# A change to a kernel

A Trainium2 kernel in Tile. Each change is traced through the code before it is run; then its result is given, and at the end why.

## The reference

~~~python
import jax, jax.numpy as jnp
from jax import lax
import numpy as np
D_MODEL = 1024
BATCH = 1
SEQ = 256
DEPTH = 1
POOL_WIDTH = D_MODEL // 2
POOL_WINDOWS = (2, 4, 8, 16)
N_POOL_GROUPS = len(POOL_WINDOWS)
POOL_GROUP = POOL_WIDTH // N_POOL_GROUPS
N_HEADS = 8
HEAD_DIM = 64
ATTN_WIDTH = N_HEADS * HEAD_DIM
MOBA_BLOCK = 256
MOBA_TOPK = 3
Q_CHUNK = 32
D_FF = 4 * D_MODEL
N_BRANCHES = 2
IN_WIDTH = POOL_WIDTH + 3 * ATTN_WIDTH + N_BRANCHES * D_MODEL
EPS = 1e-6
NEG = -1e30
kernel_name = "hybrid_pool_moba_gated_block"
def rmsnorm(x, g):
    xf = x.astype(jnp.float32)
    y = xf * lax.rsqrt(jnp.mean(xf * xf, axis=-1, keepdims=True) + EPS) * g.astype(jnp.float32)
    return y.astype(x.dtype)
def alibi_slopes(n_heads):
    return jnp.asarray(2.0 ** (-8.0 * np.arange(1, n_heads + 1) / n_heads), dtype=jnp.float32)
def pool_mixer(p, pool_w, pool_scale):
    pf = p.astype(jnp.float32)
    B, S, _ = pf.shape
    cs = jnp.concatenate([jnp.zeros_like(pf[:, :1]), jnp.cumsum(pf, axis=1)], axis=1)
    t = jnp.arange(S)
    outs = []
    for g, w in enumerate(POOL_WINDOWS):
        sl = slice(g * POOL_GROUP, (g + 1) * POOL_GROUP)
        lo = jnp.maximum(t + 1 - w, 0)
        win_sum = cs[:, 1:, sl] - cs[:, lo, sl]
        count = jnp.minimum(t + 1, w).astype(jnp.float32)[None, :, None]
        outs.append(win_sum / count - pf[:, :, sl])
    y = jnp.stack(outs, axis=2)
    y = jnp.einsum('bsgc,gcd->bsgd', y, pool_w.astype(jnp.float32))
    y = y.reshape(B, S, POOL_WIDTH) * pool_scale.astype(jnp.float32)
    return y.astype(p.dtype)
def moba_attention(q, k, v):
    B, S, H, Dh = q.shape
    nb = -(-S // MOBA_BLOCK)
    s_pad = nb * MOBA_BLOCK
    qf = q.transpose(0, 2, 1, 3).astype(jnp.float32) * (HEAD_DIM ** -0.5)
    pad = ((0, 0), (0, 0), (0, s_pad - S), (0, 0))
    kf = jnp.pad(k.transpose(0, 2, 1, 3).astype(jnp.float32), pad)
    vf = jnp.pad(v.transpose(0, 2, 1, 3).astype(jnp.float32), pad)
    kb = kf.reshape(B, H, nb, MOBA_BLOCK, Dh)
    vb = vf.reshape(B, H, nb, MOBA_BLOCK, Dh)
    slope = alibi_slopes(H)[None, :, None, None]
    t = jnp.arange(S)
    qblk = t // MOBA_BLOCK
    k_sel = min(MOBA_TOPK, nb - 1)
    if k_sel > 0:
        kmean = jnp.mean(kb, axis=3)
        gate = jnp.einsum('bhsd,bhnd->bhsn', qf, kmean)
        past = jnp.arange(nb)[None, :] < qblk[:, None]
        gate = jnp.where(past[None, None], gate, NEG)
        _, sel = lax.top_k(gate, k_sel)
    else:
        sel = jnp.zeros((B, H, S, 0), dtype=jnp.int32)
    n_chunks = S // Q_CHUNK
    q_c = qf.reshape(B, H, n_chunks, Q_CHUNK, Dh).transpose(2, 0, 1, 3, 4)
    sel_c = sel.reshape(B, H, n_chunks, Q_CHUNK, k_sel).transpose(2, 0, 1, 3, 4)
    bi = jnp.arange(B)[:, None, None]
    hi = jnp.arange(H)[None, :, None]
    kpos_in = jnp.arange(MOBA_BLOCK)
    def chunk_attn(args):
        c, qc, selc = args
        tq = c * Q_CHUNK + jnp.arange(Q_CHUNK)
        own = (c * Q_CHUNK) // MOBA_BLOCK
        k_own = lax.dynamic_slice_in_dim(kf, own * MOBA_BLOCK, MOBA_BLOCK, axis=2)
        v_own = lax.dynamic_slice_in_dim(vf, own * MOBA_BLOCK, MOBA_BLOCK, axis=2)
        ks = own * MOBA_BLOCK + kpos_in
        dist = (tq[:, None] - ks[None, :]).astype(jnp.float32)
        s_own = jnp.einsum('bhqd,bhkd->bhqk', qc, k_own) - slope * dist[None, None]
        s_own = jnp.where((ks[None, :] <= tq[:, None])[None, None], s_own, NEG)
        scores = [s_own]
        idxs = []
        for j in range(k_sel):
            idx = selc[..., j]
            kg = kb[bi, hi, idx]
            kpos = idx[..., None] * MOBA_BLOCK + kpos_in
            d = (tq[None, None, :, None] - kpos).astype(jnp.float32)
            s = jnp.einsum('bhqd,bhqkd->bhqk', qc, kg) - slope * d
            s = jnp.where((idx < own)[..., None], s, NEG)
            scores.append(s)
            idxs.append(idx)
        p = jax.nn.softmax(jnp.concatenate(scores, axis=-1), axis=-1)
        out = jnp.einsum('bhqk,bhkd->bhqd', p[..., :MOBA_BLOCK], v_own)
        for j, idx in enumerate(idxs):
            vg = vb[bi, hi, idx]
            pj = p[..., (j + 1) * MOBA_BLOCK:(j + 2) * MOBA_BLOCK]
            out = out + jnp.einsum('bhqk,bhqkd->bhqd', pj, vg)
        return out
    out = lax.map(chunk_attn, (jnp.arange(n_chunks), q_c, sel_c))
    out = out.transpose(1, 0, 3, 2, 4).reshape(B, S, H * Dh)
    return out.astype(q.dtype)
def setup_inputs(seed: int = 0) -> dict:
    key = jax.random.key(seed)
    ks = jax.random.split(key, 16)
    f32 = jnp.float32
    def nrm(k, shape, fan_in):
        return jax.random.normal(k, shape, f32) * (fan_in ** -0.5)
    def gain(k, shape):
        return 1.0 + 0.02 * jax.random.normal(k, shape, f32)
    L = DEPTH
    return {
        "x": jax.random.normal(ks[0], (BATCH, SEQ, D_MODEL), f32),
        "norm_mix_pre": gain(ks[1], (L, D_MODEL)),
        "w_in": nrm(ks[2], (L, D_MODEL, IN_WIDTH), D_MODEL),
        "b_gate": 0.01 * jax.random.normal(ks[3], (L, N_BRANCHES * D_MODEL), f32),
        "pool_w": nrm(ks[4], (L, N_POOL_GROUPS, POOL_GROUP, POOL_GROUP), POOL_GROUP),
        "pool_scale": gain(ks[5], (L, POOL_WIDTH)),
        "w_branch_pool": nrm(ks[6], (L, POOL_WIDTH, D_MODEL), POOL_WIDTH),
        "w_branch_attn": nrm(ks[7], (L, ATTN_WIDTH, D_MODEL), ATTN_WIDTH),
        "w_out": nrm(ks[8], (L, D_MODEL, D_MODEL), D_MODEL),
        "norm_mix_post": gain(ks[9], (L, D_MODEL)),
        "norm_mlp_pre": gain(ks[10], (L, D_MODEL)),
        "w_up": nrm(ks[11], (L, D_MODEL, D_FF), D_MODEL),
        "w_down": nrm(ks[12], (L, D_FF, D_MODEL), D_FF),
        "norm_mlp_post": gain(ks[13], (L, D_MODEL)),
    }
def reference(x, norm_mix_pre, w_in, b_gate, pool_w, pool_scale, w_branch_pool, w_branch_attn, w_out,
              norm_mix_post, norm_mlp_pre, w_up, w_down, norm_mlp_post):
    B, S, _ = x.shape
    h = x
    o_q = POOL_WIDTH
    o_k = o_q + ATTN_WIDTH
    o_v = o_k + ATTN_WIDTH
    o_g = o_v + ATTN_WIDTH
    for l in range(DEPTH):
        u = rmsnorm(h, norm_mix_pre[l])
        z = u @ w_in[l]
        p = z[..., :o_q]
        q = z[..., o_q:o_k].reshape(B, S, N_HEADS, HEAD_DIM)
        k = z[..., o_k:o_v].reshape(B, S, N_HEADS, HEAD_DIM)
        v = z[..., o_v:o_g].reshape(B, S, N_HEADS, HEAD_DIM)
        g = z[..., o_g:] + b_gate[l]
        g_pool, g_attn = g[..., :D_MODEL], g[..., D_MODEL:]
        y_pool = pool_mixer(p, pool_w[l], pool_scale[l]) @ w_branch_pool[l]
        y_attn = moba_attention(q, k, v) @ w_branch_attn[l]
        m = jax.nn.sigmoid(g_pool) * y_pool + jax.nn.sigmoid(g_attn) * y_attn
        h = h + rmsnorm(m @ w_out[l], norm_mix_post[l])
        u2 = rmsnorm(h, norm_mlp_pre[l])
        a = jnp.square(jax.nn.relu(u2 @ w_up[l]))
        h = h + rmsnorm(a @ w_down[l], norm_mlp_post[l])
    return h
_drawn_inputs = setup_inputs
def setup_inputs(seed=0):
    import zlib
    import numpy as np
    out = dict(_drawn_inputs(seed))
    spreads = {}
    factors = {'norm_mix_pre': 3.095,
     'b_gate': 23.742,
     'pool_scale': 10.784,
     'norm_mix_post': 10.387,
     'norm_mlp_pre': 44.023,
     'norm_mlp_post': 54.194}
    for name, (base, spread) in spreads.items():
        noise = np.random.default_rng([zlib.crc32(name.encode()), seed]).standard_normal(out[name].shape)
        drawn = base * np.exp(spread * noise) if base else spread * noise
        out[name] = __import__('jax').numpy.asarray(drawn.astype(out[name].dtype))
    for name, factor in factors.items():
        out[name] = (out[name] * factor).astype(out[name].dtype)
    return out
~~~

## The kernel

This version passes the check below.

~~~python
from contextlib import ExitStack
import concourse.bass as bass
import concourse.tile as tile
from concourse import mybir
from concourse.masks import make_identity
from concourse._compat import with_exitstack
F32 = mybir.dt.float32
F32R = mybir.dt.float32r
BF16 = mybir.dt.bfloat16
AF = mybir.ActivationFunctionType
ALU = mybir.AluOpType
AX = mybir.AxisListType
ENG = mybir.EngineType
P = 128
D = 1024
S = 256
NT = S // P
KD = D // P
H = 8
DH = 64
PW = 512
AW = 512
NG = 4
DFF = 4096
EPS = 1e-6
QSCALE = DH ** -0.5
MASKED = -1e33
@with_exitstack
def hybrid_block(ctx: ExitStack, tc: tile.TileContext, x, norm_mix_pre, w_in, b_gate, pool_w, pool_scale,
                 w_branch_pool, w_branch_attn, w_out, norm_mix_post, norm_mlp_pre, w_up, w_down,
                 norm_mlp_post, out):
    nc = tc.nc
    ctx.enter_context(tc.manual_schedule(engines={ENG.PE, ENG.Activation, ENG.DVE, ENG.SP, ENG.Pool}))
    const = ctx.enter_context(tc.tile_pool(name="const", bufs=1))
    act = ctx.enter_context(tc.tile_pool(name="act", bufs=1))
    wraw = ctx.enter_context(tc.tile_pool(name="wraw", bufs=3))
    wspl = ctx.enter_context(tc.tile_pool(name="wspl", bufs=4))
    junk = ctx.enter_context(tc.tile_pool(name="junk", bufs=1))
    small = ctx.enter_context(tc.tile_pool(name="small", bufs=2))
    psum = ctx.enter_context(tc.tile_pool(name="psum", bufs=8, space=bass.MemoryType.PSUM))
    def bank(name):
        return psum.tile([P, 512], F32, tag="bank", name=name)
    mix = ExitStack()
    mixer = mix.enter_context(tc.tile_pool(name="mixer", bufs=1))
    fill = nc.const_aps.tensor(1.0, [P, P], BF16)
    busy = bank("busy")
    def keep_busy(n):
        for _ in range(n):
            nc.tensor.matmul(busy[:, 0:P], fill, fill, start=True, stop=True)
    keep_busy(24)
    eps = const.tile([P, 1], F32, name="eps")
    nc.vector.memset(eps, EPS)
    warm = const.tile([P, 1], F32, name="warm")
    nc.scalar.activation(warm, eps, AF.Sqrt)
    ident = const.tile([P, P], F32, name="ident")
    make_identity(nc, ident)
    class Block:
        def __init__(self, w, k0, nk, c0, n, name, by=None):
            self.w, self.k0, self.nk, self.c0, self.n, self.name, self.by = w, k0, nk, c0, n, name, by or nk
        def load(self, k=0):
            if k == 0:
                self.raw = wraw.tile([P, self.nk, self.n], F32, tag="raw", name=self.name + "_r")
            r0 = (self.k0 + k) * P
            nc.sync.dma_start(self.raw[:, k:k + self.by, :], self.w[
                r0:r0 + self.by * P, self.c0:self.c0 + self.n].rearrange("(k p) c -> p k c", p=P))
        def allot(self):
            self.hi = wspl.tile([P, self.nk, self.n], F32R, tag="hi", name=self.name + "_h")
            self.lo = wspl.tile([P, self.nk, self.n], F32R, tag="lo", name=self.name + "_l")
        def split_hi(self, k=0):
            s = slice(k, k + self.by)
            nc.scalar.activation(self.hi[:, s, :], self.raw[:, s, :], AF.Copy)
        def split_lo(self, eng, k=0, c=slice(None)):
            s = slice(k, k + self.by)
            eng.tensor_tensor(self.lo[:, s, c], self.raw[:, s, c], self.hi[:, s, c].bitcast(F32), ALU.subtract)
        def split(self, shared):
            self.allot()
            for k in range(0, self.nk, self.by):
                self.split_piece(k, shared)
        def split_piece(self, k, shared):
            self.split_hi(k)
            if shared:
                self.share_lo(k)
            else:
                self.split_lo(nc.vector, k)
        def share_lo(self, k):
            cut = self.n * 11 // 16
            self.split_lo(nc.vector, k, slice(0, cut))
            self.split_lo(nc.gpsimd, k, slice(cut, self.n))
        def load_all(self):
            for k in range(0, self.nk, self.by):
                self.load(k)
    NCH = DFF // 512
    order = []
    def group(w, c0, n, rows, name, by=None):
        nk = 2048 // n
        g = [Block(w, k0, nk, c0, n, f"{name}_{k0}", by) for k0 in range(rows.start, rows.stop, nk)]
        order.extend(g)
        return g
    all_k = range(0, KD)
    bv = [Block(w_in[0], k0, 4, PW + 2 * AW, 512, f"v_{k0}", by=1) for k0 in (0, 4)]
    bq = group(w_in[0], PW, 512, all_k, "q", by=2)
    bk = group(w_in[0], PW + AW, 512, all_k, "k")
    bp = group(w_in[0], 0, 512, all_k, "p")
    bg = [group(w_in[0], PW + 3 * AW + 512 * i, 512, all_k, f"g{i}") for i in range(4)]
    bb = [group(w[0], c * 512, 512, range(0, 4), f"b{n}{c}")
          for c in range(2) for n, w in (("p", w_branch_pool), ("a", w_branch_attn))]
    bo = group(w_out[0], 0, D, all_k, "o")
    bu, bd = [None] * NCH, [None] * NCH
    for j in (0, 1):
        bu[j] = group(w_up[0], j * 512, 512, all_k, f"up{j}")
    for j in range(NCH):
        bd[j] = group(w_down[0], 0, D, range(4 * j, 4 * j + 4), f"dn{j}")
        if j + 2 < NCH:
            bu[j + 2] = group(w_up[0], (j + 2) * 512, 512, all_k, f"up{j + 2}")
    done = [0, 0]
    shared = [b for g in bb + bg[0:3] + [bq, bp, bo, bu[0], bu[1]] for b in g]
    def load_next():
        if done[0] < len(order):
            order[done[0]].load_all()
            done[0] += 1
    def next_block():
        done[1] += 1
        return order[done[1] - 1]
    def split_next(n=1):
        for _ in range(n):
            if done[1] < len(order):
                b = next_block()
                b.split(b in shared)
                load_next()
    x_sb = act.tile([P, NT, D], F32, name="x_sb")
    def load_x(t, n):
        c = slice(n * 512, (n + 1) * 512)
        nc.sync.dma_start(x_sb[:, t, c], x[0, t * P:(t + 1) * P, c])
    class Columns:
        def __init__(self, name, parts, tag):
            self.name, self.parts = name, parts
            self.n = sum(n for _, n in parts)
            self.row = mixer.tile([self.n, P], F32, tag=tag, name=name + "_row")
            self.col = const.tile([P, self.n], F32, name=name + "_col")
        def load(self):
            at = 0
            for src, n in self.parts:
                nc.sync.dma_start(self.row[at:at + n, :], src[0].rearrange("(k p) -> k p", p=P))
                at += n
        def turn(self):
            ps = bank(self.name + "_ps")
            nc.tensor.transpose(ps[:, 0:self.n], self.row, ident[0:self.n, 0:self.n])
            nc.vector.tensor_copy(self.col, ps[:, 0:self.n])
        def __getitem__(self, k):
            return self.col[:, k:k + 1]
    g_mix = Columns("g_mix", [(norm_mix_pre, KD)], "oTh")
    others = Columns("others", [(norm_mlp_pre, KD), (pool_scale, NG), (b_gate, 16)], "oTl")
    G_MLP, P_SCALE, B_GATE = 0, KD, KD + NG
    def load_v(k):
        bv[k // 4].load(k % 4)
    load_x(0, 0)
    g_mix.load()
    load_v(0)
    load_v(1)
    load_x(1, 0)
    load_v(2)
    load_x(0, 1)
    load_v(3)
    load_x(1, 1)
    for k in range(4, KD):
        load_v(k)
    load_next()
    others.load()
    dist = const.tile([P, 384], F32, name="dist")
    nc.gpsimd.iota(dist[:, 0:256], pattern=[[1, 256]], base=-P, channel_multiplier=-1,
                   allow_small_or_imprecise_dtypes=True)
    nc.gpsimd.iota(dist[:, 256:384], pattern=[[1, P]], base=0, channel_multiplier=-1,
                   allow_small_or_imprecise_dtypes=True)
    nc.gpsimd.affine_select(out=dist[:, 0:256], in_=dist[:, 0:256], compare_op=ALU.is_ge, fill=MASKED,
                            base=P, pattern=[[-1, 256]], channel_multiplier=1)
    nc.gpsimd.affine_select(out=dist[:, 256:384], in_=dist[:, 256:384], compare_op=ALU.is_ge, fill=MASKED,
                            base=0, pattern=[[-1, P]], channel_multiplier=1)
    def mm3(ps, whl, rhl, start, stop, last=0):
        (wh, wl), (rh, rl) = whl, rhl
        second, third = ((wh, rl), (wl, rh)) if last == 0 else ((wl, rh), (wh, rl))
        nc.tensor.matmul(ps, wh, rh, start=start, stop=False, skip_group_check=True)
        nc.tensor.matmul(ps, *second, start=False, stop=False, skip_group_check=True)
        nc.tensor.matmul(ps, *third, start=False, stop=stop, skip_group_check=True)
    def mm3_wide(pss, xhl, whl, start, stop):
        (xh, xl), (wh, wl) = xhl, whl
        for n, ps in enumerate(pss):
            c = slice(n * 512, (n + 1) * 512)
            nc.tensor.matmul(ps, xh, wh[:, c], start=start, stop=False, skip_group_check=True)
            nc.tensor.matmul(ps, xh, wl[:, c], start=False, stop=False, skip_group_check=True)
        for n, ps in enumerate(pss):
            c = slice(n * 512, (n + 1) * 512)
            nc.tensor.matmul(ps, xl, wh[:, c], start=False, stop=stop, skip_group_check=True)
    def tokens(hl, k, t):
        c = slice(t * P, (t + 1) * P)
        return hl[0][:, k, c], hl[1][:, k, c]
    def wide(blocks, k):
        b = blocks[k // 2]
        return b.hi[:, k % 2, :], b.lo[:, k % 2, :]
    def narrow(blocks, k, c=slice(0, 512)):
        b = blocks[k // 4]
        return b.hi[:, k % 4, c], b.lo[:, k % 4, c]
    def placed(pool, blocks, tag, name, at, room=128):
        t = pool.tile([P, blocks * S + room], F32R, tag=tag, name=name)
        return t[:, at:at + blocks * S].rearrange("p (k s) -> p k s", k=blocks)
    def two(ps):
        return ps.rearrange("p (n s) -> p n s", n=2)
    def halves():
        return [(n, slice(n * 512, (n + 1) * 512)) for n in range(2)]
    def sumsq_act(src, ss, scale=1.0):
        o = junk.tile([P, 512], BF16, name="scr_a")[:, 0:src.shape[1]]
        nc.scalar.activation(o, src, AF.Square, scale=scale, accum_out=ss)
    def sumsq_dve(src, ss):
        o = junk.tile([P, 512], BF16, name="scr_v")[:, 0:src.shape[1]]
        nc.vector.scalar_tensor_tensor(o, src, 1.0, src, op0=ALU.mult, op1=ALU.mult, accum_out=ss)
    def sumsq(src, ss):
        sumsq_act(src[:, 0:512], ss[:, 0:1])
        sumsq_act(src[:, 512:768], ss[:, 1:2])
        sumsq_dve(src[:, 768:D], ss[:, 2:3])
    def rstd(ss, rr):
        m = small.tile([P, 1], F32, name="m")
        nc.vector.tensor_scalar(m, ss[:, 0:1], ss[:, 1:2], ss[:, 2:3], op0=ALU.add, op1=ALU.add)
        yield
        sq = small.tile([P, 1], F32, name="sq")
        nc.scalar.activation(sq, m, AF.Sqrt, bias=eps, scale=1.0 / D)
        v = small.tile([P, 1], F32, name="v")
        nc.vector.tensor_scalar(v, m, -0.5 / D, -0.5 * EPS, op0=ALU.mult, op1=ALU.add)
        yield
        r = small.tile([P, 1], F32, name="r")
        nc.vector.reciprocal(r, sq)
        a = small.tile([P, 1], F32, name="nwt")
        nc.vector.scalar_tensor_tensor(a, r, r, v, op0=ALU.mult, op1=ALU.mult)
        nc.vector.scalar_tensor_tensor(rr, a, 1.5, r, op0=ALU.add, op1=ALU.mult)
        yield
    def run(chain):
        for _ in chain:
            pass
    def turn(src, k4, name):
        ps = bank(name)
        for j in range(4):
            nc.tensor.transpose(ps[:, j * P:(j + 1) * P], src[:, (4 * k4 + j) * P:(4 * k4 + j + 1) * P], ident)
        return ps
    def scaled_parts(hl, k, t, ps, gain):
        c = slice(t * P, (t + 1) * P)
        v = ps[:, (k % 4) * P:(k % 4 + 1) * P]
        hi, lo = hl[0][:, k, c], hl[1][:, k, c]
        nc.scalar.activation(hi, v, AF.Copy, scale=gain)
        nc.vector.scalar_tensor_tensor(lo, v, gain, hi.bitcast(F32), op0=ALU.mult, op1=ALU.subtract)
    crossed = [0, 4, 1, 5, 2, 6, 3, 7]
    def turned_parts(hl, t, ps, g):
        for k in crossed:
            scaled_parts(hl, k, t, ps[k // 4], g(k))
    def parts(hi, lo, v):
        nc.scalar.activation(hi, v, AF.Copy)
        nc.vector.tensor_tensor(lo, v, hi.bitcast(F32), ALU.subtract)
    v_sb = mixer.tile([P, NT, AW], F32, name="v_sb")
    u = tuple(placed(act, KD, f"uT_{i}", f"u{i}", 112) for i in "hl")
    rr = [const.tile([P, 1], F32, name=f"rr{t}") for t in range(NT)]
    def norm_x(t):
        ss = small.tile([P, 3], F32, name="ss")
        sumsq(x_sb[:, t, :], ss)
        yield
        yield from rstd(ss, rr[t])
    def u_parts(k, t):
        scaled_parts(u, k, t, xT[t, k // 4], g_mix[k])
    vps = [bank(f"v_ps{t}") for t in range(NT)]
    def v_rows(t, k, last=0):
        mm3(vps[t], tokens(u, k, t), narrow(bv, k), k == 0, k == KD - 1, last)
    for b in bv:
        b.allot()
    xT = {}
    def turn_x(t, n):
        xT[t, n] = turn(x_sb[:, t, :], n, f"x_ps{t}{n}")
    def split_v(k):
        bv[k // 4].split_piece(k % 4, True)
    g_mix.turn()
    turn_x(0, 0)
    keep_busy(9)
    nc.vector.tensor_copy(bv[0].hi[:, 0, :], bv[0].raw[:, 0, :])
    u_parts(0, 0)
    bv[0].share_lo(0)
    v_rows(0, 0, last=1)
    u_parts(1, 0)
    turn_x(1, 0)
    split_v(1)
    v_rows(0, 1)
    u_parts(0, 1)
    v_rows(1, 0)
    turn_x(0, 1)
    u_parts(1, 1)
    v_rows(1, 1)
    for k in range(2, KD):
        if k == 3:
            turn_x(1, 1)
        split_v(k)
        for t in range(NT):
            u_parts(k, t)
            v_rows(t, k)
        if k == 3:
            load_next()
    for b in bq:
        b.allot()
    bq[0].split_piece(0, True)
    done[1] += 2
    bq[0].split_piece(2, True)
    bq[1].split_piece(0, True)
    bq[1].split_piece(2, True)
    load_next()
    load_next()
    others.turn()
    pw = const.tile([P, NG, P], F32, name="pw")
    nc.sync.dma_start(pw, pool_w[0].rearrange("g c d -> c g d"))
    spread = mixer.tile([P, S], F32, tag="pt0", name="spread")
    rrow = const.tile([P, S], F32, name="rrow")
    def norms_x():
        chains = [norm_x(t) for t in range(NT)]
        for c in chains:
            next(c)
        bk[0].allot()
        bk[0].split_hi()
        for _ in range(3):
            for c in chains:
                next(c)
        for t in range(NT):
            nc.vector.tensor_scalar(spread[:, t * P:(t + 1) * P], ident, 0.0, rr[t], op0=ALU.mult, op1=ALU.add)
        bk[0].split_lo(nc.vector)
        done[1] += 1
        load_next()
    def evac_v():
        for t in range(NT):
            nc.scalar.activation(v_sb[:, t, :], vps[t], AF.Copy, scale=rr[t])
    def turn_factors():
        rps = bank("rr_ps")
        for t in range(NT):
            nc.tensor.transpose(rps[:, t * P:(t + 1) * P], spread[:, t * P:(t + 1) * P], ident)
        nc.vector.tensor_copy(rrow, rps[:, 0:S])
    def by_token(dst, ps):
        nc.vector.tensor_tensor(dst, two(ps), rrow[:, None, :].to_broadcast([P, 2, S]), ALU.mult)
    prob = mixer.tile([P, H, 384], F32, tag="prob", name="prob")
    def fill_slopes(heads, eng):
        for h in heads:
            eng.tensor_scalar(prob[:, h, :], dist, 2.0 ** (-8.0 * (h + 1) / H), None, op0=ALU.mult)
    def feature(ps, j, blocks, f, k):
        mm3(ps[:, j * S:(j + 1) * S], narrow(blocks, k, slice(f * P, (f + 1) * P)), (u[0][:, k, :], u[1][:, k, :]),
            k == 0, k == KD - 1)
    def features(blocks, f2, evac, name, ahead=2, early=None):
        ps = bank(f"{name}_ps{f2}")
        for j in range(2):
            for k in range(KD):
                feature(ps, j, blocks, 2 * f2 + j, k)
        if early:
            early(2 * f2, ps)
        if f2 == 0:
            split_next(ahead)
        if evac:
            evac(2 * f2, ps)
        return ps
    stacked = mixer.tile([P, 2 * H * S + 32], F32R, tag="sg", name="stacked")
    k2, q2 = (stacked[:, a:a + H * S].rearrange("p (h s) -> p h s", h=H) for a in (0, H * S + 16))
    ql = [placed(mixer, 4, "q_yh", "ql0", 16), placed(mixer, 4, "pt2", "ql1", 16, room=64)]
    own = [slice(i * DH, (i + 1) * DH) for i in range(2)]
    def zero_ql():
        for f in range(2):
            for i in range(2):
                nc.gpsimd.memset(ql[f][own[1 - i], i:i + 3:2, :].bitcast(F32), 0.0)
    def evac_q(f, ps):
        v = two(ps)
        for i in range(2):
            hs = slice(2 * f + i, 2 * f + i + 3, 2)
            r, other = own[i], own[1 - i]
            nc.scalar.activation(q2[r, hs, :], v[r], AF.Copy, scale=QSCALE)
            nc.gpsimd.dma_start(q2[other, hs, :], q2[r, hs, :])
            nc.vector.scalar_tensor_tensor(ql[f // 2][r, i:i + 3:2, :], v[r], QSCALE, q2[r, hs, :].bitcast(F32),
                                           op0=ALU.mult, op1=ALU.subtract)
    def evac_k(f, ps):
        v = mixer.tile([P, 2, S], F32, tag=("pt1", "k_yl")[f // 2], name=f"k{f}")
        by_token(v, ps)
        for i in range(2):
            hs = slice(2 * f + i, 2 * f + i + 3, 2)
            r, other = own[i], own[1 - i]
            nc.scalar.activation(k2[r, hs, :], v[r], AF.Copy)
            nc.vector.tensor_tensor(k2[other, hs, :], v[r], k2[r, hs, :].bitcast(F32), ALU.subtract)
    zero_ql()
    norms_x()
    fill_slopes(range(4), nc.gpsimd)
    qps = [bank(f"q_ps{f2}") for f2 in range(2)]
    for k in range(KD):
        for f2 in range(2):
            feature(qps[f2], 0, bq, 2 * f2, k)
    split_next()
    evac_v()
    for f2 in range(2):
        for k in range(KD):
            feature(qps[f2], 1, bq, 2 * f2 + 1, k)
        evac_q(2 * f2, qps[f2])
    turn_factors()
    fill_slopes(range(4, H), nc.gpsimd)
    features(bk, 0, None, "k", early=evac_k)
    k_ps1 = features(bk, 1, None, "k")
    nmax = mixer.tile([P, H, 2], F32, name="nmax")
    ssum = mixer.tile([P, 2, H], F32, name="ssum")
    rsum = mixer.tile([P, 2, H], F32, name="rsum")
    spans = ((1, 0, 256), (0, 256, 384))
    def scores(hp):
        pss = [bank(f"s_ps{2 * hp + i}") for i in range(2)]
        for i in range(2):
            h = 2 * hp + i
            for t in (1, 0):
                c, o = slice(t * P, (t + 1) * P), pss[i][:, (1 - t) * S:(2 - t) * S]
                nc.tensor.matmul(o, q2[:, h, c], k2[:, h, :], start=True, stop=False, skip_group_check=True)
                nc.tensor.matmul(o, ql[h // 4][:, h % 4, c], k2[:, h, :], start=False, stop=True, skip_group_check=True)
        for i in range(2):
            h = 2 * hp + i
            for t, a, b in spans:
                nc.vector.scalar_tensor_tensor(prob[:, h, a:b], pss[i][:, a:b], rr[t], prob[:, h, a:b],
                                               op0=ALU.mult, op1=ALU.add)
        hs = slice(2 * hp, 2 * hp + 2)
        for t, a, b in spans:
            nc.vector.tensor_reduce(nmax[:, hs, t], prob[:, hs, a:b], axis=AX.X, op=ALU.max, negate=True)
        for h in range(2 * hp, 2 * hp + 2):
            for t, a, b in spans:
                nc.scalar.activation(prob[:, h, a:b], prob[:, h, a:b], AF.Exp, bias=nmax[:, h, t:t + 1],
                                     accum_out=ssum[:, t, h:h + 1])
    pTs = {}
    def turn_probs(hp):
        for h in range(2 * hp, 2 * hp + 2):
            pp = bank(f"t_ps{h}")
            nc.tensor.transpose(pp[:, 0:P], prob[:, h, 256:384], ident)
            nc.tensor.transpose(pp[:, P:2 * P], prob[:, h, 0:P], ident)
            nc.tensor.transpose(pp[:, 2 * P:3 * P], prob[:, h, P:2 * P], ident)
            pTs[h] = mixer.tile([P, 384], F32, tag="pT", name=f"pT{h}", bufs=4)
            nc.scalar.activation(pTs[h], pp[:, 0:384], AF.Copy)
    def attend(po, hp):
        for h in range(2 * hp, 2 * hp + 2):
            c = slice(h * DH, (h + 1) * DH)
            nc.tensor.matmul(po[0][:, c], pTs[h][:, 0:P], v_sb[:, 0, c], start=True, stop=True, skip_group_check=True)
            nc.tensor.matmul(po[1][:, c], pTs[h][:, P:2 * P], v_sb[:, 0, c], start=True, stop=False,
                             skip_group_check=True)
            nc.tensor.matmul(po[1][:, c], pTs[h][:, 2 * P:3 * P], v_sb[:, 1, c], start=False, stop=True,
                             skip_group_check=True)
    o_sb = mixer.tile([P, NT, AW], F32, name="o_sb")
    oT = tuple(mixer.tile([P, 4, S], F32R, tag=f"oT{i}", name=f"oT{i}") for i in "hl")
    def attended(po):
        nc.vector.reciprocal(rsum, ssum)
        for t in range(NT):
            nc.vector.tensor_tensor(o_sb[:, t, :].rearrange("p (h d) -> p h d", h=H),
                                    po[t].rearrange("p (h d) -> p h d", h=H),
                                    rsum[:, t, :, None].to_broadcast([P, H, DH]), ALU.mult)
    def turn_attended():
        for t in range(NT):
            c = slice(t * P, (t + 1) * P)
            ps = turn(o_sb[:, t, :], 0, f"ot_ps{t}")
            parts(oT[0][:, :, c], oT[1][:, :, c], ps.rearrange("p (f s) -> p f s", f=4))
    PAD = 16
    pt = []
    def pool_rows():
        i = len(pt)
        pt.append(mixer.tile([P, NG, PAD + S], F32, tag=f"pt{i}", name=f"pt{i}"))
        nc.gpsimd.memset(pt[i][:, :, 0:PAD], 0.0)
    pool_rows()
    pool_rows()
    rc = const.tile([P, NG, PAD], F32, name="rc")
    nc.gpsimd.iota(rc, pattern=[[0, NG], [1, PAD]], base=1, channel_multiplier=0, allow_small_or_imprecise_dtypes=True)
    for g in range(NG):
        nc.gpsimd.tensor_scalar(rc[:, g, :], rc[:, g, :], float(2 << g), None, op0=ALU.min)
    def evac_p(f, ps):
        by_token(pt[0][:, f:f + 2, PAD:], ps)
    yT = []
    def pool(g):
        src, dst, sh = pt[0 if g == 0 else 1 + (g + 1) % 2], pt[1 + g % 2], 1 << g
        nc.vector.tensor_tensor(dst[:, g:, PAD:], src[:, g:, PAD:], src[:, g:, PAD - sh:PAD + S - sh], ALU.add)
        y = dst[:, g, :]
        nc.vector.tensor_tensor(y[:, PAD:2 * PAD], y[:, PAD:2 * PAD], rc[:, g, :], ALU.mult)
        nc.vector.tensor_tensor(y[:, PAD:2 * PAD], y[:, PAD:2 * PAD], pt[0][:, g, PAD:2 * PAD], ALU.subtract)
        nc.vector.scalar_tensor_tensor(y[:, 2 * PAD:], y[:, 2 * PAD:], 1.0 / (2 << g), pt[0][:, g, 2 * PAD:],
                                       op0=ALU.mult, op1=ALU.subtract)
        yT.append(y[:, PAD:])
    yp = []
    def split_pool():
        parts(pws[0], pws[1], pw)
        for g in range(NG):
            nc.scalar.activation(ys[0][:, g, :], yT[g], AF.Copy)
            nc.gpsimd.tensor_tensor(ys[1][:, g, :], yT[g], ys[0][:, g, :].bitcast(F32), ALU.subtract)
    def pool_project(g2):
        if not yp:
            yp.extend(placed(mixer, NG, t, t[2:], a) for t, a in (("q_yh", 0), ("k_yl", 16)))
        ps = bank(f"y_ps{g2}")
        for j in range(2):
            g = 2 * g2 + j
            mm3(ps[:, j * S:(j + 1) * S], (pws[0][:, g, :], pws[1][:, g, :]), (ys[0][:, g, :], ys[1][:, g, :]),
                True, True)
        for j in range(2):
            g = 2 * g2 + j
            v, sc = ps[:, j * S:(j + 1) * S], others[P_SCALE + g]
            nc.scalar.activation(yp[0][:, g, :], v, AF.Copy, scale=sc)
            nc.vector.scalar_tensor_tensor(yp[1][:, g, :], v, sc, yp[0][:, g, :].bitcast(F32),
                                           op0=ALU.mult, op1=ALU.subtract)
    def begin_split():
        b = next_block()
        b.allot()
        b.split_hi()
        def end():
            b.split_lo(nc.vector)
            load_next()
        return end
    def gates(i, f2):
        def evac(f, ps):
            c = 4 * i + f
            for j in range(2):
                nc.scalar.activation(sg[:, c + j, :], sg[:, c + j, :], AF.Sigmoid, bias=others[B_GATE + c + j])
        def early(f, ps):
            by_token(sg[:, 4 * i + f:4 * i + f + 2, :], ps)
            if (i, f2) == (3, 1):
                begin_split()()
        features(bg[i], f2, evac, f"g{i}", early=early)
    nc.scalar.activation(warm, eps, AF.Exp)
    scores(0)
    scores(1)
    evac_k(2, k_ps1)
    features(bp, 0, None, "p", early=evac_p)
    po = [bank(f"o_ps{t}") for t in range(NT)]
    turn_probs(0)
    features(bp, 1, evac_p, "p")
    turn_probs(1)
    scores(2)
    scores(3)
    pool_rows()
    sg = mixer.tile([P, 16, S], F32, tag="sg", name="sg")
    nc.vector.reciprocal(rc, rc)
    pool(0)
    pool(1)
    gates(0, 0)
    attend(po, 0)
    attend(po, 1)
    gates(0, 1)
    pool(2)
    pool(3)
    turn_probs(2)
    turn_probs(3)
    gates(1, 0)
    attend(po, 2)
    attend(po, 3)
    attended(po)
    ys_pws = mixer.tile([P, 2, NG, S + P], F32R, tag="prob", name="ys_pws")
    ys = [ys_pws[:, i, :, 0:S] for i in range(2)]
    pws = [ys_pws[:, i, :, S:S + P] for i in range(2)]
    gates(1, 1)
    turn_attended()
    split_pool()
    gates(2, 0)
    pool_project(0)
    gates(2, 1)
    pool_project(1)
    def broadcast(src, name):
        t = const.tile([P, D], F32, name=name)
        nc.sync.dma_start(t, bass.AP(tensor=src.tensor, offset=src.offset, ap=[[0, P], [1, D]]))
        return t
    g_mix_post = broadcast(norm_mix_post[0], "g_mix_post")
    g_mlp_post = broadcast(norm_mlp_post[0], "g_mlp_post")
    gates(3, 0)
    gates(3, 1)
    nc.scalar.activation(warm, eps, AF.Sqrt)
    m = tuple(placed(act, KD, f"uT_{i}", f"m{i}", 0) for i in "hl")
    for c in range(2):
        for f2 in range(2):
            f = 4 * c + 2 * f2
            pp, pa = bank(f"bp_ps{f}"), bank(f"ba_ps{f}")
            sp, sa = sg[:, f:f + 2, :], sg[:, 8 + f:10 + f, :]
            end_split = begin_split()
            for ps, w, y, g in ((pp, bb[2 * c], yp, sp), (pa, bb[2 * c + 1], oT, sa)):
                for j in range(2):
                    cs = slice((2 * f2 + j) * P, (2 * f2 + j + 1) * P)
                    for k in range(4):
                        mm3(ps[:, j * S:(j + 1) * S], narrow(w, k, cs), (y[0][:, k, :], y[1][:, k, :]), k == 0, k == 3)
                nc.vector.tensor_tensor(g, two(ps), g, ALU.mult)
                if ps is pp and (c, f2) == (1, 1):
                    end_split()
                    end_split = begin_split()
            nc.vector.tensor_tensor(sp, sp, sa, ALU.add)
            mh, ml = (x[:, f:f + 2, :] for x in m)
            nc.scalar.activation(mh, sp, AF.Copy)
            end_split()
            nc.vector.tensor_tensor(ml, sp, mh.bitcast(F32), ALU.subtract)
    mix.close()
    work = ctx.enter_context(tc.tile_pool(name="work", bufs=2))
    h_sb = work.tile([P, NT, D], F32, name="h_sb", bufs=1)
    u2 = tuple(work.tile([P, KD, S], F32R, name=f"u2{i}", bufs=1) for i in "hl")
    work.tile([P, 16], F32, name="gap", bufs=1)
    def gained(dst, ps, g, c):
        nc.vector.tensor_tensor(dst[:, c], ps, g[:, c], ALU.mult)
    def out_proj(t, ks, pss, n=None):
        for k in ks:
            if n is None:
                mm3_wide(pss, tokens(m, k, t), wide(bo, k), k == 0, k == KD - 1)
            else:
                h, l = wide(bo, k)
                c = slice(n * 512, (n + 1) * 512)
                mm3(pss[n], tokens(m, k, t), (h[:, c], l[:, c]), k == 0, k == KD - 1)
    def resid(t, pss, meanwhile=None):
        h = h_sb[:, t, :]
        ss = small.tile([P, 3], F32, name="ss")
        rr = small.tile([P, 1], F32, name="rr")
        nc.gpsimd.memset(ss[:, 2:3], 0.0)
        sumsq_act(pss[0], ss[:, 0:1])
        gained(h, pss[0], g_mix_post, slice(0, 512))
        sumsq_act(pss[1], ss[:, 1:2])
        chain = rstd(ss, rr)
        next(chain)
        next(chain)
        gained(h, pss[1], g_mix_post, slice(512, D))
        if meanwhile:
            meanwhile()
        run(chain)
        for n, c in halves():
            nc.vector.scalar_tensor_tensor(h[:, c], h[:, c], rr, x_sb[:, t, c], op0=ALU.mult, op1=ALU.add)
    def split_on_pool():
        b = next_block()
        b.allot()
        b.split_hi()
        b.split_lo(nc.gpsimd)
        load_next()
    r2 = [const.tile([P, 1], F32, name=f"r2_{t}") for t in range(NT)]
    def row_factor(t):
        ss = small.tile([P, 3], F32, name="ss")
        rr = small.tile([P, 1], F32, name="rr")
        sumsq(h_sb[:, t, :], ss)
        run(rstd(ss, rr))
        nc.vector.tensor_tensor(r2[t], rr, rr, ALU.mult)
    def up_parts(j):
        return tuple(work.tile([P, 4, S], F32R, tag=f"a{i}", name=f"a{i}{j}") for i in "hl")
    def squared_relu(ps, name):
        r = work.tile([P, 512], F32, tag="relu", name="relu" + name)
        nc.scalar.activation(r, ps, AF.Relu)
        a = work.tile([P, 512], F32, tag="a", name="a" + name)
        nc.vector.tensor_tensor(a, ps, r, ALU.mult)
        return a
    a0 = up_parts(0)
    def up_tokens(t, ks, ps):
        for k in ks:
            mm3(ps, tokens(u2, k, t), narrow(bu[0], k), k == 0, k == 7)
    def up_turned(t, a):
        ps = turn(a, 0, f"ut_ps{t}")
        c = slice(t * P, (t + 1) * P)
        parts(a0[0][:, :, c], a0[1][:, :, c], ps.rearrange("p (f s) -> p f s", f=4))
    def up_half(j, f2, a):
        ps = bank(f"up_ps{j}_{f2}")
        for i in range(2):
            cs = slice((2 * f2 + i) * P, (2 * f2 + i + 1) * P)
            for k in range(KD):
                mm3(ps[:, i * S:(i + 1) * S], narrow(bu[j], k, cs), (u2[0][:, k, :], u2[1][:, k, :]),
                    k == 0, k == KD - 1)
        if f2 == 0:
            split_next(2)
        q = two(squared_relu(ps, f"{j}_{f2}"))
        parts(a[0][:, 2 * f2:2 * f2 + 2, :], a[1][:, 2 * f2:2 * f2 + 2, :], q)
    po = [[bank(f"wo_ps{t}{n}") for n in range(2)] for t in range(NT)]
    def g_mlp(k):
        return others[G_MLP + k]
    out_proj(0, range(KD), po[0])
    resid(0, po[0])
    out_proj(1, range(4), po[1])
    split_next()
    split_on_pool()
    hT = [turn(h_sb[:, 0, :], k4, f"h_ps0{k4}") for k4 in range(2)]
    turned_parts(u2, 0, hT, g_mlp)
    out_proj(1, range(4, KD - 2), po[1])
    for n in range(2):
        out_proj(1, range(KD - 2, KD), po[1], n)
    resid(1, po[1], split_on_pool)
    p0 = bank("up_ps0_0")
    up_tokens(0, range(KD - 2), p0)
    hT = [turn(h_sb[:, 1, :], 0, "h_ps10")]
    up_tokens(0, range(KD - 2, KD - 1), p0)
    hT.append(turn(h_sb[:, 1, :], 1, "h_ps11"))
    up_tokens(0, range(KD - 1, KD), p0)
    turned_parts(u2, 1, hT, g_mlp)
    at = squared_relu(p0, "0_0")
    p1 = bank("up_ps0_1")
    up_tokens(1, crossed, p1)
    split_next()
    up_turned(0, at)
    row_factor(0)
    at = squared_relu(p1, "0_1")
    a1 = up_parts(1)
    up_half(1, 0, a1)
    up_turned(1, at)
    row_factor(1)
    up_half(1, 1, a1)
    pd = [[bank(f"d_ps{t}{n}") for n in range(2)] for t in range(NT)]
    o_out = work.tile([P, NT, D], F32, name="o_out", bufs=1)
    def finish(t):
        o = o_out[:, t, :]
        ss = small.tile([P, 3], F32, name="ss")
        rr = small.tile([P, 1], F32, name="rr")
        def gain(a, b):
            nc.vector.scalar_tensor_tensor(o[:, a:b], pd[t][a // 512][:, a % 512:a % 512 + b - a], r2[t],
                                           g_mlp_post[:, a:b], op0=ALU.mult, op1=ALU.mult)
        nc.gpsimd.memset(ss[:, 2:3], 0.0)
        sumsq_act(pd[t][0], ss[:, 0:1], r2[t])
        gain(0, 512)
        sumsq_act(pd[t][1], ss[:, 1:2], r2[t])
        chain = rstd(ss, rr)
        next(chain)
        next(chain)
        gain(512, 768)
        nc.scalar.activation(o[:, 768:D], pd[t][1][:, 256:512], AF.Copy, scale=r2[t])
        nc.gpsimd.tensor_tensor(o[:, 768:D], o[:, 768:D], g_mlp_post[:, 768:D], ALU.mult)
        run(chain)
        for a, b in ((0, 384), (384, 768), (768, D)):
            nc.vector.scalar_tensor_tensor(o[:, a:b], o[:, a:b], rr, h_sb[:, t, a:b], op0=ALU.mult, op1=ALU.add)
            nc.sync.dma_start(out[0, t * P:(t + 1) * P, a:b], o[:, a:b])
    prev, nxt = a0, a1
    for j in range(NCH):
        last = j == NCH - 1
        for t, k in [(t, k) for t in range(NT) for k in range(4)]:
            if last and t == NT - 1:
                continue
            mm3_wide(pd[t], tokens(prev, k, t), wide(bd[j], k), j == 0 and k == 0, last and k == 3)
        split_next(2)
        if last:
            break
        if j + 2 < NCH:
            a = up_parts(j + 2)
            up_half(j + 2, 0, a)
            up_half(j + 2, 1, a)
        else:
            a = None
        prev, nxt = nxt, a
    finish(0)
    for n, c in halves():
        for k in range(4):
            h, l = wide(bd[-1], k)
            mm3(pd[1][n], tokens(prev, k, 1), (h[:, c], l[:, c]), False, k == 3)
    finish(1)
_INS = ["x", "norm_mix_pre", "w_in", "b_gate", "pool_w", "pool_scale", "w_branch_pool", "w_branch_attn", "w_out",
        "norm_mix_post", "norm_mlp_pre", "w_up", "w_down", "norm_mlp_post"]
_OUTS = [((1, S, D), "float32")]
def kernel(**inputs):
    import numpy as _np
    import concourse.bacc as _bacc
    import concourse.tile as _tile
    from concourse import mybir as _mybir
    from concourse.bass_utils import run_bass_kernel_spmd as _run
    nc = _bacc.Bacc("TRN2", target_bir_lowering=False, num_devices=1)
    arrays, args = {}, []
    for name in _INS:
        a = _np.ascontiguousarray(inputs[name])
        arrays[f"in_{name}_dram"] = a
        args.append(nc.dram_tensor(f"in_{name}_dram", a.shape, _mybir.dt.from_np(a.dtype), kind="ExternalInput").ap())
    for i, (shape, dtype) in enumerate(_OUTS):
        dt = _mybir.dt.from_np(_np.dtype(dtype))
        args.append(nc.dram_tensor(f"out_{i}_dram", shape, dt, kind="ExternalOutput").ap())
    with _tile.TileContext(nc) as tc:
        hybrid_block(tc, *args)
    r = _run(nc, [arrays], core_ids=[0])
    got = tuple(r.results[0][f"out_{i}_dram"] for i in range(len(_OUTS)))
    return got[0]
~~~

## The check

Each version is built for the chip and then run in the instruction-level simulator with its race detector on. The run must end, and the outputs must be finite and agree with the reference within bounds. A version can fail by a data race, a semaphore race, a deadlock, NaN or inf, wrong values, a read of memory that it has not written, or a refusal by the build. The simulator fills memory that was never written with NaN and refuses most reads of bytes that still belong to an earlier tile. Tile gives a tile its slot at its first write; tiles of one tag take their slots in the order in which the code first writes them, while other ready work may be reordered; a deadlock over slots is found when the kernel is built.

## Change 1, to the kernel above

~~~diff
--- before.py
+++ after.py
@@ -708,6 +708,32 @@
         for a, b in ((0, 384), (384, 768), (768, D)):
             nc.vector.scalar_tensor_tensor(o[:, a:b], o[:, a:b], rr, h_sb[:, t, a:b], op0=ALU.mult, op1=ALU.add)
             nc.sync.dma_start(out[0, t * P:(t + 1) * P, a:b], o[:, a:b])
+    def finish_last(t):
+        o = o_out[:, t, :]
+        ss = small.tile([P, 3], F32, name="ss")
+        r2n = work.tile([P, 1], F32, name="r2n", bufs=1)
+        nc.vector.tensor_scalar(r2n, r2[t], -0.5 * D ** 0.5, None, op0=ALU.mult)
+        eps_sum = work.tile([P, 1], F32, name="eps_sum", bufs=1)
+        nc.vector.memset(eps_sum, D * EPS)
+        rest = small.tile([P, 1], F32, name="v")
+        for i, (a, b) in enumerate(last_pieces):
+            ps = pd[t][a // 512][:, a % 512:a % 512 + b - a]
+            sumsq_act(ps, ss[:, i:i + 1], r2[t])
+            nc.vector.scalar_tensor_tensor(o[:, a:b], ps, r2n, g_mlp_post[:, a:b], op0=ALU.mult, op1=ALU.mult)
+            if i == 1:
+                nc.vector.tensor_scalar(rest, ss[:, 0:1], ss[:, 1:2], eps_sum, op0=ALU.add, op1=ALU.add)
+        m = small.tile([P, 1], F32, name="m")
+        nc.vector.tensor_tensor(m, ss[:, 2:3], rest, ALU.add)
+        r = small.tile([P, 1], F32, name="r")
+        nc.vector.tensor_scalar(r, m, 0.0, -0.5, op0=ALU.add, op1=ALU.mult)
+        a = small.tile([P, 1], F32, name="nwt")
+        nc.vector.scalar_tensor_tensor(a, r, r, m, op0=ALU.mult, op1=ALU.mult)
+        rr = small.tile([P, 1], F32, name="rr")
+        nc.vector.scalar_tensor_tensor(rr, a, -3.0, r, op0=ALU.add, op1=ALU.mult)
+        for a, b in ((0, 512), (512, D)):
+            nc.vector.scalar_tensor_tensor(o[:, a:b], o[:, a:b], rr, h_sb[:, t, a:b], op0=ALU.mult, op1=ALU.add)
+            nc.sync.dma_start(out[0, t * P:(t + 1) * P, a:b], o[:, a:b])
+    last_pieces = ((0, 512), (512, 768), (768, D))
     prev, nxt = a0, a1
     for j in range(NCH):
         last = j == NCH - 1
@@ -726,11 +752,11 @@
             a = None
         prev, nxt = nxt, a
     finish(0)
-    for n, c in halves():
+    for a, b in last_pieces:
         for k in range(4):
             h, l = wide(bd[-1], k)
-            mm3(pd[1][n], tokens(prev, k, 1), (h[:, c], l[:, c]), False, k == 3)
-    finish(1)
+            mm3(pd[1][a // 512][:, a % 512:a % 512 + b - a], tokens(prev, k, 1), (h[:, a:b], l[:, a:b]), False, k == 3)
+    finish_last(1)
 _INS = ["x", "norm_mix_pre", "w_in", "b_gate", "pool_w", "pool_scale", "w_branch_pool", "w_branch_attn", "w_out",
         "norm_mix_post", "norm_mlp_pre", "w_up", "w_down", "norm_mlp_post"]
 _OUTS = [((1, S, D), "float32")]
~~~

### Trace

1. The hunks in order.
- Hunk 1a adds `finish_last(t)`. It uses `small` tags `ss`, `v`, `m`, `r`, `nwt`, `rr`; new `work` tiles `r2n` and `eps_sum` (bufs=1); `pd[t]` banks; `o_out`, `h_sb`, `g_mlp_post`, `r2[t]`; and two output DMAs of 512 columns.
- Hunk 1b adds `last_pieces = ((0, 512), (512, 768), (768, D))`.
- Hunk 2 replaces the two-half closing matmul loop for t=1 by three column pieces, and `finish(1)` by `finish_last(1)`.

2. Names and shadowing. In `finish_last`, `a` is a loop integer, then the `nwt` tile, then an integer again in the store loop. The tile is last used in `scalar_tensor_tensor(rr, a, -3.0, r, ...)`, before the store loop rebinds it. `m` and `rr` are local to the function. In the outer loop `a, b` overwrite the outer `a` (None by then), while `prev` already holds the parts of chunk 7. `last_pieces` is bound before either use. Closed.

3. The matmul pieces. `mm3(pd[1][a // 512][:, a % 512:a % 512 + b - a], ...)` gives:
- (0,512): bank `pd[1][0]`, columns 0:512.
- (512,768): bank `pd[1][1]`, columns 0:256.
- (768,1024): bank `pd[1][1]`, columns 256:512.
The weights `h[:, a:b]` have widths 512, 256 and 256, matching the outputs. Each piece runs k=0..3 with three matmuls, `start` always False. Could a missing start lose the sum? For t=1, `mm3_wide` ran with `start` true at j=0, k=0 over all 512 columns of each bank, setting the bits of every column, and no later start touches those banks. The Trainium skill's PSUM page says a matmul without `first_mm` adds where the bit is set. All 1024 columns receive chunk 7 once. Closed.

4. Bank sharing. Piece 1's readers (ACT `Square`, DVE gain) use columns 0:256 of `pd[1][1]`, while piece 2's matmuls write columns 256:512 of the same bank. Does a collision follow? In code order every matmul of the three pieces is traced before `finish_last`, and Tile serializes same-bank pairs of two engines within a tensor. ACT and DVE reads of one bank are serialized in the same way. No unordered pair is left.

5. `ss` columns. i=0,1,2 write `ss[:, 0:1]`, `1:2` and `2:3` through `accum_out`. `rest` is written at i==1, after columns 0 and 1. Column 2 is read by `m` after i=2. The memset of `finish` is absent here, but column 2 is now written by the third sum. `scr_a` is cut to `src.shape[1]` (512, 256, 256). Every byte read has been written.

6. Slots. `ss`, `v`, `m`, `r`, `nwt` and `rr` each have two slots. `finish(0)` and `row_factor` used earlier tiles of these tags, and all their accessors precede `finish_last` in the text. No new tile needs a slot whose holder waits on a later instruction. `sq` is simply not taken. No cycle. `r2n` and `eps_sum` are four bytes a partition before padding, so growth is small.

7. Operand legality. `tensor_scalar(r2n, r2[t], const, None, op0=...)` has the form of `fill_slopes`. `tensor_scalar(rest, ss0, ss1, eps_sum, ...)` has two fp32 pointer scalars of one dtype, as the skill's scalar-operand section asks. The gain op has one PSUM tensor, an SBUF `g_mlp_post` tensor and an SBUF pointer scalar, so at most one PSUM input. All start at partition 0. Nothing to refuse.

8. Stores. Columns 0:512 and 512:1024 of rows 128..255 are each written once, after their own DVE op. Every output element is covered.

9. The arithmetic. The target factor for t=1 is 1/sqrt(M/D + EPS), where M is the sum of squares of `pd*r2`. With `eps_sum = D * EPS`, `m` = M + D·EPS, so the target is sqrt(D)/sqrt(m). `r2n` folds in -0.5·sqrt(D) = -16. The last lines compute a = r·r·m and rr = (a - 3)·r. If r were m^-0.5, a would be 1, rr would be -2·m^-0.5, and the product with -16 would be 32·m^-0.5, the right value. So the scheme needs r near m^-0.5.

10. What writes r? `nc.vector.tensor_scalar(r, m, 0.0, -0.5, op0=ALU.add, op1=ALU.mult)` computes (m + 0)·(-0.5) = -m/2. This is a product, not an inverse root. No `Sqrt` or `reciprocal` occurs anywhere in `finish_last`. Then a = m³/4 and rr = (m³/4 - 3)·(-m/2), about -m⁴/8. Could this still be right for some m? Only by accident, so the size of m is needed.

11. Size of m. `norm_mlp_pre` is about 44, so the normalised u2 has rms 44. `w_up` has variance 1/1024, so the up projection has deviation near 44. Its relu squared has second moment 1.5·44⁴, about 5.6e6. `w_down` has variance 1/4096 over 4096 rows, so each down output has variance about 5.6e6. `pd` carries an unnormalised u2 squared, and `r2[t]` puts the factor back, so `pd*r2` is that output. Over 1024 columns m is about 5.8e9.

12. Following the numbers in fp32: r is about -2.9e9; r·r about 8.4e18; a about 4.9e28; rr about -1.4e38, just below the fp32 limit 3.4e38. Rows with m above about 7.2e9 would overflow in rr already. Then `o` holds `pd*r2*(-16)*g_mlp_post`, about 2400·16·54 = 2e6 in magnitude. The final op forms `o * rr`, about 2e6·1.4e38, which exceeds the limit: any |o| above about 2.4 gives inf at this rr. A row norm half as large would lower rr by 2⁸ (m by 4, fourth power) to about 5e35, and typical o of 1e6 would still overflow. Adding `h_sb` leaves inf, and the DMA stores it for t=1.

13. Weighing. The riskiest memory access, the shared `pd[1][1]` bank in pieces, closes by text order and Tile's bank tracking. No wait, slot or legality fault was found. The `ALU.mult` with -0.5 where an inverse root is needed is certain on every schedule. The values are wrong by a huge factor and leave fp32 range in the final `scalar_tensor_tensor`, if not in `rr`, so the forecast is inf before any comparison of finite values.

Verdict before the run: it produces NaN or inf (chance of passing: 2 in 100).

### Result

The version produced NaN or inf.

~~~text
NonfiniteError: rr_3468 has 1 nonfinite elements, 0.78125%
~~~

## Trying a fix

Step 10 found this fault: `op1=ALU.mult` makes `r` minus half of `m`. The message matches step 12's overflow in `rr`: 1 of 128 elements, 0.78125%, is nonfinite, one row above the bound. The repair must supply `m` to the power -0.5.

~~~diff
--- before.py
+++ after.py
@@ -726,5 +726,5 @@
         nc.vector.tensor_tensor(m, ss[:, 2:3], rest, ALU.add)
         r = small.tile([P, 1], F32, name="r")
-        nc.vector.tensor_scalar(r, m, 0.0, -0.5, op0=ALU.add, op1=ALU.mult)
+        nc.vector.tensor_scalar(r, m, 0.0, -0.5, op0=ALU.add, op1=ALU.pow)
         a = small.tile([P, 1], F32, name="nwt")
         nc.vector.scalar_tensor_tensor(a, r, r, m, op0=ALU.mult, op1=ALU.mult)
~~~

With a power, `r` is near 1.3e-5 for `m` near 5.8e9, `a` is near 1 and `rr` near -2r, which `r2n` turns into 32 times `r`, the right factor. The step through `a` also refines `r`. Operands, slots and order stay the same, and `m` is positive because `eps_sum` is in it. The risk is that the build refuses `pow`, which no printed line uses; that weighs little against the fitting constants. Chance of passing: 90 in 100.

The patched version was refused by the build.

~~~text
DOES NOT COMPILE: (TensorScalarPtr: I-3465)Source Kernel "kernel:"File "kernel.py",line 728 [INTERNAL_ERROR] [NCC_IXCG864] ISA check failed
 6# 0x000055779336659B in bin/walrus_driver
[cut]
~~~

### A second try, on top of the first

The first try named the fault rightly, but its patch fell short: the build refused the cure before any run. The message names a `TensorScalarPtr`, I-3465, at line 728, with `ISA check failed` under NCC_IXCG864; the trace is cut and names no operand. Counted from the hunk's 708, line 728 is the patched `tensor_scalar` into `r`. That line built with `ALU.mult`, and only its second operation changed, so `ALU.pow` in this vector instruction is what the check refuses. A repair has to supply an inverse root from instructions that build. `rstd` has them: an `AF.Sqrt` activation into an `sq` tile, then `nc.vector.reciprocal`. This place serves because the lines for `a` and `rr` then still refine `r`, and `r2n`, `eps_sum` and the three pieces stay.

~~~diff
--- before.py
+++ after.py
@@ -726,5 +726,7 @@
         nc.vector.tensor_tensor(m, ss[:, 2:3], rest, ALU.add)
         r = small.tile([P, 1], F32, name="r")
-        nc.vector.tensor_scalar(r, m, 0.0, -0.5, op0=ALU.add, op1=ALU.pow)
+        sq = small.tile([P, 1], F32, name="sq")
+        nc.scalar.activation(sq, m, AF.Sqrt)
+        nc.vector.reciprocal(r, sq)
         a = small.tile([P, 1], F32, name="nwt")
         nc.vector.scalar_tensor_tensor(a, r, r, m, op0=ALU.mult, op1=ALU.mult)
~~~

Both instructions already build in `rstd`. `sq` near 7.6e4 gives `r` near 1.3e-5, so `a` is near 1, `rr` near -2r, and the product with `r2n` is 32 times `r`, as step 9 asks. Tag `sq` has two slots whose earlier holders are used only before this point, so no cycle arises. Tile orders the crossing to ScalarE and back. What remains is a value fault that the overflow hid; the algebra shows none. Chance of passing: 95 in 100.

The patched version passed the check.

The run confirms that the Sqrt activation and the reciprocal give the step a usable seed, with outputs within bounds; the patched version was not run on a chip. The patch cures the fault and keeps the pieces, `r2n`, `eps_sum` and the two stores. It gives up a tail without a square root: the trip to ScalarE and back that `rstd` makes returns. No printed line shows the slip elsewhere.

## Why change 1 failed

The lines for `a` and `rr` are a Newton step, which refines an estimate near m^-0.5 and cannot make one. That rule comes from the code's arithmetic. Before the change, `finish(1)` called `rstd`, whose `AF.Sqrt` activation and `reciprocal` supplied the estimate.

A chip would be harmed too: the same fp32 arithmetic gives values far from the reference.

The refused build gives a second rule: the vector `tensor_scalar` that built with `ALU.mult` did not pass the ISA check with `ALU.pow` in its place.

The trace in hindsight. The forecast was right. Step 10 decided it, and step 12 sized it and already allowed that some rows overflow in `rr`; the message settles that open point in favour of `rr`, before the final `scalar_tensor_tensor` is reported. The patched version keeps the column pieces, the shared `pd[1][1]` bank, the `ss` columns and the older tags' slots, so the closings of steps 3 to 6 stand in the simulator.

To carry over. When a norm's square root and reciprocal are replaced by a seed and a Newton step, substitute the seed's actual expression into the step and check that it approximates m^-0.5, then put the input's scale through each power to see where fp32 ends.
